# A change to a kernel

A Trainium2 kernel in raw Bass. Each change is traced through the code before it is run; then its result is given, and at the end why.

## The inputs

From the reference program:

~~~python
D_MODEL = 1024
BATCH = 1
SEQ = 256
DEPTH = 2
DEC_BATCH = 8
DEC_SEQ = 16
PAST_LEN = 512
CHUNK = 64
N_A = max(1, DEPTH // 2)
N_B = DEPTH - N_A
EPS = 1e-6
D_FF = 2816
PLE_DIM = 256
SSM_EXPAND = 2
D_INNER = SSM_EXPAND * D_MODEL
SSM_HEAD_DIM = 64
SSM_HEADS = D_INNER // SSM_HEAD_DIM
SSM_GROUPS = 4
SSM_HPG = SSM_HEADS // SSM_GROUPS
D_STATE = 128
CONV_W = 4
GN = SSM_GROUPS * D_STATE
CONV_DIM = D_INNER + 2 * GN
IN_A = D_INNER + CONV_DIM + SSM_HEADS
SSD_CHUNK = CHUNK
MLA_HEADS = 16
Q_LORA = 512
KV_LORA = 256
QK_NOPE = 64
QK_ROPE = 32
V_HEAD = 64
ROPE_BASE = 10000.0
ATTN_SCALE = (QK_NOPE + QK_ROPE) ** -0.5
Q_BLOCK = 128
kernel_name = 'yoco_ssd_mla_macaron_stream_step'
~~~

The reference program's inputs, by name, type and shape:

~~~text
x_prompt: float32 [1, 256, 1024]
x_sample: float32 [8, 16, 1024]
p_prompt: float32 [2, 1, 256, 256]
p_sample: float32 [2, 8, 16, 256]
state_conv: float32 [1, 8, 3, 3072]
state_ssm: float32 [1, 8, 32, 64, 128]
cache_kv_latent: float32 [8, 512, 256]
cache_k_rope: float32 [8, 512, 32]
ln_ffn1: float32 [2, 1024]
w1_gate: float32 [2, 1024, 2816]
w1_up: float32 [2, 1024, 2816]
w1_down: float32 [2, 2816, 1024]
ln_mix: float32 [2, 1024]
ln_ffn2: float32 [2, 1024]
w2_gate: float32 [2, 1024, 2816]
w2_up: float32 [2, 1024, 2816]
w2_down: float32 [2, 2816, 1024]
ln_ple: float32 [2, 1024]
w_ple_in: float32 [2, 256, 1024]
w_ple_gate: float32 [2, 1024, 1024]
a_in_proj: float32 [1, 1024, 5152]
a_conv_w: float32 [1, 4, 3072]
a_conv_b: float32 [1, 3072]
a_dt_bias: float32 [1, 32]
a_A_log: float32 [1, 32]
a_D: float32 [1, 32]
a_norm: float32 [1, 2048]
a_out_proj: float32 [1, 2048, 1024]
ln_kv: float32 [1024]
w_kv_a: float32 [1024, 288]
kv_norm: float32 [256]
kr_norm: float32 [32]
w_kv_b: float32 [256, 2048]
k_norm: float32 [64]
b_w_dq: float32 [1, 1024, 512]
b_q_norm: float32 [1, 512]
b_w_q_b: float32 [1, 512, 1536]
b_qn_nope: float32 [1, 64]
b_qn_rope: float32 [1, 32]
b_w_o: float32 [1, 1024, 1024]
~~~

## The kernel

This version passes the check below. Parts that the changes do not touch are left out, as marked.

~~~python
import concourse.bass as bass
from concourse import mybir
from contextlib import ExitStack
import numpy as np
F32 = mybir.dt.float32
F32R = mybir.dt.float32r
ALU = mybir.AluOpType
ACT = mybir.ActivationFunctionType
AX = mybir.AxisListType
P = 128
D_MODEL = 1024
SEQ, STREAMS, STEPS = 256, 8, 16
TOK = SEQ + STREAMS * STEPS
TT = TOK // P
KD = D_MODEL // P
# ... lines 16 to 24 left out
PAST = 512
KEYS = PAST + STEPS
MH, NOPE, ROPE, VH = 16, 64, 32, 64
QD = NOPE + ROPE
Q_LORA, KV_LORA = 512, 256
SCALE = (NOPE + ROPE) ** -0.5
# ... lines 31 to 37 left out
BASE, WIDTH = {}, []
# ... lines 39 to 57 left out
def build(nc, T):
    ctx = ExitStack()
    with ctx:
        def sb(name, shape, dt=F32, c=ctx):
            return c.enter_context(nc.sbuf_tensor(name, shape, dt))
        def sem(name):
            return ctx.enter_context(nc.semaphore(name))
        h = sb("h", [P, KD, TOK])
        xh = sb("xh", [P, KD, TOK], F32R)
        xl = sb("xl", [P, KD, TOK], F32R)
# ... lines 68 to 121 left out
            S = sb("S", [P, STREAMS, 512], F32, ssd)
# ... lines 123 to 134 left out
        with ExitStack() as mla:
# ... lines 136 to 138 left out
            Qs = sb("Qs", [P, STREAMS, MH, STEPS], F32, mla)
            with ExitStack() as split:
                wk = sb("wk", [P, 2, MH * NOPE], F32, split)
            wkl = sb("wkl", [P, 2, MH * NOPE], F32R, mla)
            wkh = sb("wkh", [P, 2, MH * NOPE], F32R, mla)
# ... lines 144 to 147 left out
            cTh = sb("cTh", [P, 2, 2, KEYS], F32R, mla)
# ... lines 149 to 151 left out
            krow = sb("krow", [P, TT, QD], F32, mla)
# ... lines 153 to 155 left out
            with ExitStack() as split:
                cTb = sb("cTb", [P, 2, 2, KEYS], F32, split)
            cTl = sb("cTl", [P, 2, 2, KEYS], F32R, mla)
            sq5 = sb("sq5", [P, 2, 512], F32, mla)
            rsn = sb("rsn", [P, MH], F32, mla)
            kn = sb("kn", [P, 2, 8 * QD], F32, mla)
            Pb = sb("Pb", [P, 2, 640], F32, mla)
            gq = sb("gq", [P, 3], F32, mla)
            sm = sb("sm", [P, 96], F32, mla)
# ... lines 165 to 182 left out
        rsT = std
        rsT2 = sqt
# ... lines 185 to 188 left out
        qgr = Pb[:, 0, 0:Q_LORA]
# ... lines 190 to 192 left out
        kraw = sq5[:, :, :].rearrange("p a c -> p (a c)")[0:3 * ROPE, 0:KEYS]
        def q_stack(b):
            return (xh if b < STREAMS // 2 else xl)[:, 2 * (b % 4):2 * (b % 4) + 2, SEQ:TOK]
        def k_stack(b):
            return wkh[0:3 * ROPE, b % 2, 0:KEYS]
# ... lines 198 to 204 left out
        filled = sem("filled")
# ... lines 206 to 295 left out
        rs_ev = sem("rs_ev")
        rs_st = sem("rs_st")
        rk_ld = [sem(f"rk_ld{i}") for i in range(2)]
        s_added = sem("s_added")
        cq_ready = sem("cq_ready")
        cq_std = sem("cq_std")
        cqn_ready = sem("cqn_ready")
        cq_turn_ps = sem("cq_turn_ps")
        cq_hi = sem("cq_hi")
        cq_lo = sem("cq_lo")
        q_sq = sem("q_sq")
        q_sum = sem("q_sum")
        q_std = sem("q_std")
        gq_ready = sem("gq_ready")
        qb_evac = sem("qb_evac")
        q_rows_ready = sem("q_rows_ready")
        q_turn_ps = sem("q_turn_ps")
        q_kept = sem("q_kept")
        w_ld = sem("w_ld")
        ex_ps = sem("ex_ps")
        key_sq = sem("key_sq")
        key_sum = sem("key_sum")
        key_std = sem("key_std")
        key_rows_ready = sem("key_rows_ready")
        key_turn_ps = sem("key_turn_ps")
        key_kept = sem("key_kept")
        vp_ps = sem("vp_ps")
        vp_ev = sem("vp_ev")
# ... lines 324 to 329 stand in the diff
        pt_ev = sem("pt_ev")
        po_ps = sem("po_ps")
        oh_ready = sem("oh_ready")
        ol_ready = sem("ol_ready")
        c_ld = [sem(f"c_ld{i}") for i in range(2)]
        rope_ld = sem("rope_ld")
        cn_ld = [sem(f"cn_ld{i}") for i in range(2)]
        sc_ps = sem("sc_ps")
        s_max_ready = sem("s_max_ready")
        s_exp_ready = sem("s_exp_ready")
        s_out_kept = sem("s_out_kept")
        s_head_ps = sem("s_head_ps")
        out_st = sem("out_st")
        mask_ld = sem("mask_ld")
        block = ctx.enter_context(nc.Block())
        MIX, PI, PG, KV, DQ, QB, WO = (BASE[x] for x in ("mix", "pi0", "pg0", "kv", "dq", "qb", "wo"))
        PIN_BANK, PG_BANK = (4, 5, 6, 0, 1, 2, 3, 4), (5, 6, 0, 1)
        KV_BANK = (2, 3, 5)
        ITEMS = 6
        EX_BANK = (0, 1, 4, 5)
        UNITS = 2 * STREAMS
        CRED = SLOTS
        IN_BANK = (6, 7, 1, 2, 6, 7, 6, 7, 6, 7)
        def in_block(g, b):
            return MIX + 1 + MIX_ORDER.index(("in", g, b))
        def out_block(g, b):
            return MIX + 1 + MIX_ORDER.index(("out", g, b))
        def f_bank(g, j):
# ... lines 358 to 364 left out
        def y_hi(g, k):
            return yh[:, k, :] if g < GROUPS - 1 else xh[:, 4 + k, :]
        def y_lo(g, k):
            return yl[:, k, :] if g < GROUPS - 1 else xl[:, 4 + k, :]
# ... lines 369 to 376 left out
        rs_rows = nc.dram_tensor("rs_rows", (STREAMS, MH, KEYS), F32, kind="Internal").ap()
        kr_rows = nc.dram_tensor("kr_rows", (ROPE, STREAMS * STEPS), F32, kind="Internal").ap()
        def rs_past(b0, b1, at, n):
            return bass.AP(rs_rows.tensor, b0 * MH * KEYS + at, [[KEYS, MH * (b1 - b0)], [1, n]])
        def rs_spread(u):
            return bass.AP(rs_rows.tensor, u * (MH // 2) * KEYS, [[KEYS, MH // 2], [0, STEPS], [1, KEYS]])
# ... lines 383 to 403 left out
        def _(pool):
            c = [KD]
            def step(ins):
                c[0] += 1
                ins.then_inc(sq_step, 1)
                pool.wait_ge(sq_step, c[0])
# ... lines 410 to 419 left out
            pool.memset(ones[:, :], 1.0).then_inc(filled, 1)
            pool.memset(xp[:, :, :], 0.0).then_inc(filled, 1)
# ... lines 422 to 429 left out
            pool.memset(Cm[:, :, :], 0.0).then_inc(filled, 1)
# ... lines 431 to 463 left out
            pool.memset(krow[:, :, :], 0.0).then_inc(filled, 1)
# ... lines 465 to 468 left out
            pool.dma_start(T["kr"], krow[:, :, NOPE:QD]).then_inc(out_st, 16)
# ... lines 470 to 475 left out
            pool.dma_start(wv[:], T["wv"]).then_inc(w_ld, 16)
            pool.wait_ge(gq_ready, 2)
            for e in range(4 * TT):
                t, H2, x, qr = e % TT, ROPE // 2, q_rope(e), q_rows(e)[:, :, NOPE:QD]
                xs_ = q_sin
                pool.wait_ge(qb_evac, e + 1)
                if e:
                    pool.wait_ge(q_rows_ready, e)
                pool.tensor_tensor(xs_, x, bc(sinr[:, t, :], (P, 4, ROPE), 1), ALU.mult)
                step(pool.tensor_tensor(qr, x, bc(cosr[:, t, :], (P, 4, ROPE), 1), ALU.mult))
                pool.tensor_tensor(qr[:, :, 0:H2], qr[:, :, 0:H2], xs_[:, :, H2:ROPE], ALU.subtract)
                pool.tensor_tensor(qr[:, :, H2:ROPE], qr[:, :, H2:ROPE], xs_[:, :, 0:H2], ALU.add).then_inc(q_rows_ready, 1)
            pool.wait_ge(out_st, 16 * 3)
            pool.wait_ge(cT_ready, 1)
            pool.dma_start(mk, T["mk"]).then_inc(mask_ld, 16)
            pool.dma_start(kr_rows, krT[NOPE:QD, SEQ:TOK]).then_inc(rope_ld, 16)
            pool.memset(Pb[:, :, KEYS:640], 0.0).then_inc(filled, 1)
            for b in range(STREAMS):
                if b >= 2:
                    pool.wait_ge(past_ps, 8 * (b - 1))
                pool.dma_start(cTb[:, b % 2, :, 0:PAST], T["cacheT"][b]).then_inc(c_ld[b % 2], 16)
                if b == 2:
                    pool.wait_ge(rs_ev, 1)
                    pool.dma_start(bass.AP(rs_rows.tensor, PAST, [[KEYS, MH], [MH * KEYS, STREAMS], [1, STEPS]]),
                                   rsT2[0:MH, P:2 * P]).then_inc(rs_st, 16)
                elif b == 3:
                    pool.wait_ge(stack_hi, 2)
# ... lines 503 to 511 stand in the diff
            def past_keys(b):
                if b < 2:
                    pool.wait_ge(past_ps, 8 * (STREAMS - 1 + b))
                    pool.dma_start(cTb[:, b, :, 0:PAST], T["cacheT"][b]).then_inc(c_ld[b], 16)
                else:
                    pool.wait_ge(qc_ps, 8)
                    pool.wait_ge(past_lo, STREAMS + b)
                    pool.dma_start(craw, T["cacheT"][b]).then_inc(c_ld[b % 2], 16)
            def past_rope(b):
                if b:
                    pool.wait_ge(stack_lo, 2 + b)
                else:
                    pool.wait_ge(rope_ld, 80)
                pool.dma_start(kraw[:, 0:PAST], T["krcT"][b]).then_inc(rope_ld, 16)
                pool.dma_start(kraw[:, PAST:KEYS], kr_spread(b)).then_inc(rope_ld, 16)
            def past_values(b):
                pool.wait_ge(po_ps, MH + 2 * max(b - 1, 0))
                pool.dma_start(cnat[:, b % 2], T["cache"][b]).then_inc(cn_ld[b % 2], 16)
                pool.dma_start(vnew[0:STEPS, b % 2, :], ckv[STEPS * b:STEPS * b + STEPS, 2, :]).then_inc(cn_ld[b % 2], 16)
            def past_rstd_rows(u):
                if u >= 2:
                    pool.wait_ge(s_added, u - 1)
# ... lines 534 to 539 stand in the diff
            past_rstd_rows(0)
            past_rstd_rows(1)
            pool.wait_ge(p_masked, MH)
            pool.memset(vnew, 0.0).then_inc(filled, 1)
            pool.wait_ge(filled, 6)
            past_values(0)
            past_values(1)
            pool.wait_ge(rs_ev, 3)
# ... lines 548 to 562 stand in the diff
            squares(6)
            pool.dma_start(praw, T["p"][1]).then_inc(p_ld, 16)
            squares(7)
            for k in range(KD):
                pool.wait_ge(h_new, 8 * NORMS + k + 1)
                pool.dma_start(T["y"][:, k, :], h[:, k, :]).then_inc(out_st, 16)
            pool.wait_ge(out_st, 16 * (3 + KD))
        @block.scalar
        def _(act):
            A = nc.scalar.activation
            c = [0]
            def step(ins):
                c[0] += 1
                ins.then_inc(act_chain, 1)
                act.wait_ge(act_chain, c[0])
            def hi_split(n, i=0):
                if n >= NBLK:
                    return
                r = n % SLOTS
                act.wait_ge(raw_loaded[r], i * 16 + 16 * (n // SLOTS + 1))
                act.wait_ge(blk, i * SLOTS + (n + 1))
                w = WIDTH[n]
                A(whi[:, r, 0:w], raw[:, r, 0:w], ACT.Copy).then_inc(hi_ready, 1)
            def norm_std(m):
                act.preload_act_table(ACT.Sqrt)
                act.wait_ge(ms_ready, m + (m < 5))
                A(std[:, :], bank[NORM_BANK[m]][:, 0:TOK], ACT.Sqrt, bias=EPS, scale=1.0 / D_MODEL).then_inc(std_ready, 1)
            def x_hi(m, k):
                act.wait_ge(h_new, 8 * m + k + 1)
                A(xh[:, k, :], h[:, k, :], ACT.Copy, scale=gains[:, m, k:k + 1]).then_inc(xh_ready, 1)
            def gate_up(u, m=None):
                base = BASE[f"gu{u}"]
                def pair(i, n0, last=False):
                    for j in range(2):
# ... lines 597 to 603 left out
                        A(ah[:, i * 2 + (n0 // 2 + j), :], tu[:, j, :], ACT.Copy).then_inc(ah_ready, 1)
# ... lines 605 to 611 left out
            def down(u, m):
                for j in range(KD):
                    if u % 2 and j == KD - 2:
                        act.wait_ge(p_ld, 16 * (4 + u // 2))
                        A(phi[:, :, :], praw, ACT.Copy).then_inc(ph_ready, 1)
# ... lines 617 to 619 left out
            def kx_hi(k):
                act.wait_ge(h_new, 32 + k + 1)
                A(kxh[:, k, :], h[:, k, :], ACT.Copy, scale=gains[:, NORMS, k:k + 1]).then_inc(kxh_ready, 1)
            def ple_act(l, m):
                for i in range(2):
# ... lines 625 to 629 left out
                    for jj in range(4):
                        A(pin[:, 4 * i + jj, :], bank[PIN_BANK[4 * i + jj]][:, 0:TOK], ACT.Copy).then_inc(pin_ready, 1)
# ... lines 632 to 638 left out
            for r in range(AHEAD):
                act.wait_ge(raw_loaded[r], 16)
                A(whi[:, r, 0:WIDTH[r]], raw[:, r, 0:WIDTH[r]], ACT.Copy).then_inc(hi_ready, 1)
# ... lines 642 to 660 left out
            def in_proj(g, b):
# ... lines 662 to 664 left out
                if b < 6:
                    ch = channels(g, b)
                    step(A(samp(xp[:, s, :])[:, :, 0:3], cstate[:, ch, :].rearrange("p (s t) -> p s t", t=3), ACT.Copy))
                    act.wait_ge(in_evac, 10 * g + b + 1)
                    A(cy[:, s, 0:CW], xp[:, s, 0:CW], ACT.Identity, bias=cw[:, ch, CONV_W:CONV_W + 1],
                      scale=cw[:, ch, 0:1]).then_inc(c0_ready, 1)
                    A(cout[:, ch, 0:3], xp[:, s, SEQ:SEQ + 3], ACT.Copy)
                    A(cout[:, ch, 3:27].rearrange("p (s t) -> p s t", t=3), samp(xp[:, s, :])[:, :, STEPS:STEPS + 3],
                      ACT.Copy).then_inc(cout_ready, 1)
# ... lines 674 to 677 left out
            def dt_exps():
# ... lines 679 to 681 left out
                A(dv[3], dv[2], ACT.Exp, scale=-1.0).then_inc(dt_act, 1)
                act.wait_ge(dt_dve, 2)
                A(dv[5], dv[4], ACT.Ln).then_inc(dt_act, 1)
            def decay_exps():
                act.wait_ge(ac_ps, 1)
                A(acsT[:, :], bank[4][0:HEADS, 0:TOK], ACT.Copy)
# ... lines 688 to 692 left out
            def seg_diff(g, t):
                act.wait_ge(seg_ld[t], 16 * (g + 1))
                for hh in range(HPG):
                    v = seg[:, t, tiles(hh)]
                    ins = A(v, v, ACT.Relu, bias=acs[:, t, HPG * g + hh:HPG * g + hh + 1], scale=-1.0)
                step(ins)
            def seg_exps(g):
                for t in range(TT):
                    A(seg[:, t, :], seg[:, t, :], ACT.Exp, scale=-1.0).then_inc(decay_ready, 1)
# ... lines 702 to 704 left out
            def y_split(g, i):
                act.wait_ge(y_ready, 4 * g + i + 1)
                A(y_hi(g, i), zs[:, i, :], ACT.Copy, scale=ang[:, 4 * g + i:4 * g + i + 1]).then_inc(yh_ready, 1)
# ... lines 708 to 760 left out
            A(std[:, :], bank[4][:, 0:TOK], ACT.Sqrt, bias=EPS, scale=1.0 / D_INNER).then_inc(y_std, 1)
# ... lines 762 to 780 left out
            def token_std(m, x):
                act.wait_ge(rt_ps, x + 1)
                A(rows[:, x, :], bank[4][:, 0:TT], ACT.Sqrt, bias=EPS, scale=1.0 / D_MODEL).then_inc(row_std, 1)
# ... lines 784 to 788 left out
            for t in range(TT):
# ... lines 790 to 792 left out
                A(rsc[:, t, 2:3], rsc[:, t, 0:1], ACT.Sqrt, bias=EPS, scale=1.0 / KV_LORA)
                A(rsc[:, t, 3:4], rsc[:, t, 1:2], ACT.Sqrt, bias=EPS, scale=1.0 / ROPE).then_inc(kv_std, 1)
            gate_up(2)
            act.wait_ge(cT_ps, 1)
            for k in range(2):
                A(cT[:, k, :], bank[5 + k][:, 0:TOK], ACT.Copy)
            A(krT[0:QD, :], bank[4][0:QD, 0:TOK], ACT.Copy).then_inc(cT_ready, 1)
# ... lines 800 to 803 left out
            for t in range(TT):
                act.wait_ge(cq_ready, t + 1)
                step(A(sq5[:, 0, :], cqr[:, t, :], ACT.Square, accum_out=rsc[:, t, 0:1]))
                A(rsc[:, t, 2:3], rsc[:, t, 0:1], ACT.Sqrt, bias=EPS, scale=1.0 / Q_LORA).then_inc(cq_std, 1)
            act.wait_ge(cq_turn_ps, 1)
            for k in range(4):
                A(xh[:, k, :], bank[4 + k][:, 0:TOK], ACT.Copy).then_inc(cq_hi, 1)
# ... lines 811 to 816 left out
            def q_evac(e):
                cg, t = divmod(e, TT)
                act.wait_ge(q_turn_ps, e + 1)
                src = bank[6 + e % 2][0:QD, :].rearrange("p (h t) -> p h t", h=4)
                if t < 2:
                    A(Qp[0:QD, 4 * cg:4 * cg + 4, tiles(t)], src, ACT.Copy, scale=gq[0:QD, 2:3]).then_inc(q_kept, 1)
                else:
                    A(Qs[0:QD, :, 4 * cg:4 * cg + 4, :],
                      bank[6 + e % 2][0:QD, :].rearrange("p (h b q) -> p b h q", h=4, q=STEPS),
                      ACT.Copy, scale=gq[0:QD, 2:3]).then_inc(q_kept, 1)
            act.wait_ge(gq_ready, 1)
            for cg in range(4):
# ... lines 829 to 831 left out
                for t in range(TT):
# ... lines 833 to 839 left out
                    A(sm[:, o + 8:o + 12], sm[:, o:o + 4], ACT.Sqrt, bias=EPS, scale=1.0 / NOPE)
                    A(sm[:, o + 12:o + 16], sm[:, o + 4:o + 8], ACT.Sqrt, bias=EPS, scale=1.0 / ROPE).then_inc(q_std, 1)
# ... lines 842 to 853 left out
            def key_evac(w):
                t, g = divmod(w, 2)
                act.wait_ge(key_turn_ps, w + 1)
                for x in range(2):
                    last = A(Kp[0:QD, 8 * g + 4 * x:8 * g + 4 * x + 4, tiles(t)],
                             bank[2 + x][0:QD, :].rearrange("p (h t) -> p h t", h=4), ACT.Copy)
                last.then_inc(key_kept, 1)
            key_square(0)
            for w in range(ITEMS):
# ... lines 863 to 866 left out
                A(sm[:, o + 8:o + 16], sm[:, o:o + 8], ACT.Sqrt, bias=EPS, scale=1.0 / NOPE).then_inc(key_std, 1)
# ... lines 868 to 870 left out
            for k in range(2):
                A(wkh[:, k, :], wk[:, k, :], ACT.Copy).then_inc(wk_hi, 1)
            for v in range(4):
                act.wait_ge(vp_ps, v + 1)
                A(Vp[:, v // 2, 512 * (v % 2):512 * (v % 2) + 512], bank[4 + v][:, :], ACT.Copy).then_inc(vp_ev, 1)
            def past_split(b):
                act.wait_ge(c_ld[b % 2], 16 * (b // 2 + 1))
                A(cTh[:, b % 2, :, 0:PAST], cTb[:, b % 2, :, 0:PAST], ACT.Copy).then_inc(past_hi, 1)
# ... lines 879 to 885 left out
            def p_exp(x):
                s, o = x % 2, 48 + 8 * (x % 2)
                act.wait_ge(p_max_ready, x + 1)
                A(Pb[:, s, 0:128], Pb[:, s, 0:128], ACT.Exp, bias=sm[:, o + 2:o + 3], scale=SCALE, accum_out=sm[:, o + 4:o + 5])
                A(Pb[:, s, 128:384], Pb[:, s, 128:384], ACT.Exp, bias=sm[:, o + 3:o + 4], scale=SCALE,
                  accum_out=sm[:, o + 5:o + 6]).then_inc(p_exp_ready, 1)
# ... lines 892 to 894 left out
            for x in range(MH):
# ... lines 896 to 899 left out
                if x == 1:
                    act.wait_ge(rs_turn_ps, 1)
                    A(rsT2[0:MH, P:2 * P], bank[2][0:MH, 0:P], ACT.Copy).then_inc(rs_ev, 1)
                act.wait_ge(pt_ps, x + 1)
                A(PT[:, 0:384], bank[6][:, 0:384], ACT.Copy).then_inc(pt_ev, 1)
                if x in (2, 4):
                    y = (xh, xl)[x // 4]
                    act.wait_ge(q_kept, 12)
                    A(y[NOPE:QD, :, SEQ:TOK], Qs[NOPE:QD, 2 * x - 4:2 * x, :, :].rearrange("p b h q -> p (b h q)").rearrange(
                        "p (k c) -> p k c", k=KD), ACT.Copy).then_inc(stack_hi, 1)
                if x == MH - 2:
                    act.wait_ge(past_sum, 48)
                    A(ksq[:, :, 0:6], ksq[:, :, 0:6], ACT.Sqrt, bias=EPS, scale=1.0 / NOPE).then_inc(past_std, 1)
                if x == MH - 1:
                    act.wait_ge(rs_turn_ps, 2)
                    A(rsT[0:6 * MH, :], bank[2][0:6 * MH, 0:3 * P], ACT.Copy)
                    A(rsT2[0:6 * MH, 0:P], bank[2][0:6 * MH, 3 * P:4 * P], ACT.Copy).then_inc(rs_ev, 1)
# ... lines 917 to 920 left out
                if x % 2:
                    act.wait_ge(po_ps, x + 1)
                    A(xh[:, x // 2, 0:SEQ], bank[7 if x // 2 % 2 else 3][:, 0:SEQ], ACT.Copy).then_inc(oh_ready, 1)
            def keys_split(b):
                s = b % 2
                act.wait_ge(c_ld[s], 16 * (STREAMS // 2 + b // 2 + 1))
                if b >= 2:
                    act.wait_ge(sc_ps, 2 * b - 2)
                A(cTh[:, s, :, 0:PAST], craw if b >= 2 else cTb[:, s, :, 0:PAST], ACT.Copy)
                A(cTh[:, s, :, PAST:KEYS], cT[:, :, SEQ + STEPS * b:SEQ + STEPS * b + STEPS], ACT.Copy).then_inc(past_hi, 1)
                act.wait_ge(rope_ld, 80 + 32 * (b + 1))
                A(k_stack(b), kraw, ACT.Copy).then_inc(stack_hi, 1)
            act.wait_ge(past_sum, 8 * STREAMS)
            A(ksq[:, :, 6:8], ksq[:, :, 6:8], ACT.Sqrt, bias=EPS, scale=1.0 / NOPE).then_inc(past_std, 1)
            keys_split(0)
            for j in range(8):
                act.wait_ge(qc_ps, j + 1)
                for k in range(2):
                    ins = A(QCh[:, k, :, 2 * j:2 * j + 2, :],
                            bank[j % 4][:, tiles(k, 2 * P)].rearrange("p (h b q) -> p b h q", h=2, b=STREAMS), ACT.Copy)
                ins.then_inc(qc_hi, 1)
            act.preload_act_table(ACT.Exp)
            act.wait_ge(rs_turn_ps, 3)
            act.wait_ge(rs_st, 16 * 3)
            A(rsT[0:2 * MH, :], bank[4][0:2 * MH, 0:3 * P], ACT.Copy)
            A(rsT2[0:2 * MH, 0:P], bank[4][0:2 * MH, 3 * P:4 * P], ACT.Copy).then_inc(rs_ev, 1)
            def s_exp(u):
                s, o = u % 2, 64 + 8 * (u % 2)
# ... lines 949 to 954 stand in the diff
                if g == 0 and b >= 2:
                    act.wait_ge(po_ps, MH + 2 * b - 2)
                A(PTs[:, b % 2, 0:4, tiles(g)], bank[6].rearrange("p (k q) -> p k q", k=4), ACT.Copy)
                A(PTs[:, b % 2, 4, tiles(g)], bank[0][:, 0:P], ACT.Copy).then_inc(pt_ev, 1)
            def s_latent(n):
                b, k = divmod(n, 2)
                act.wait_ge(po_ps, MH + n + 1)
# ... lines 962 to 973 stand in the diff
            act.wait_ge(sc_ps, UNITS)
            for b in range(AHEAD):
                hi_split(WO + b)
            for n in range(UNITS - 2, UNITS):
                s_latent(n)
            for x in range(MH // 2):
                act.wait_ge(s_head_ps, x + 1)
                A(xh[:, x, SEQ:TOK], bank[x % 2][:, 0:P], ACT.Copy).then_inc(oh_ready, 1)
            for b in range(8):
                hi_split(WO + b + 3)
            act.wait_ge(blk, CRED + WO + 8)
            for k in range(KD):
                x_hi(6, k)
            gate_up(3, 6)
            down(3, 7)
            ple_act(1, 7)
        @block.vector
        def _(dve):
            V = nc.vector
            c = [0]
            def step(ins):
                c[0] += 1
                ins.then_inc(dve_chain, 1)
                dve.wait_ge(dve_chain, c[0])
            def lo_split(n, i=0):
                if n >= NBLK:
                    return
# ... lines 1001 to 1004 left out
            def norm_rstd(m):
                dve.wait_ge(std_ready, m + (m < 5))
                V.reciprocal(rstd[:, m % 2, :], std[:, :]).then_inc(rstd_ready, 1)
                dve.wait_ge(rstd_ready, m + (m < 5))
            def x_lo(m, k):
                dve.wait_ge(xh_ready, 8 * m + k + 1)
                V.scalar_tensor_tensor(out=xl[:, k, :], in0=h[:, k, :], scalar=gains[:, m, k:k + 1],
                                       in1=xh[:, k, :].bitcast(F32), op0=ALU.mult, op1=ALU.subtract).then_inc(xl_ready, 1)
# ... lines 1013 to 1096 left out
            dve.wait_ge(filled, 2)
# ... lines 1098 to 1126 left out
            def dt_step(i):
# ... lines 1128 to 1130 left out
                if i == 0:
# ... lines 1132 to 1134 left out
                    step(V.reciprocal(dv[6], dv[4]))
# ... lines 1136 to 1155 left out
            def b_rows(g):
# ... lines 1157 to 1160 left out
                dve.wait_ge(filled, 3)
# ... lines 1162 to 1254 left out
            for g in range(GROUPS):
# ... lines 1256 to 1272 left out
                elif not last:
# ... lines 1274 to 1310 left out
            step(V.reciprocal(rstd[:, 0, :], std[:, :]))
# ... lines 1312 to 1342 left out
            def token_rows(x):
                dve.wait_ge(row_std, x + 1)
                V.reciprocal(rows[:, x, :], rows[:, x, :]).then_inc(rows_ready, 1)
# ... lines 1346 to 1355 left out
            dve.wait_ge(filled, 4)
            for t in range(TT):
                dve.wait_ge(kv_std, t + 1)
                step(V.reciprocal(rsc[:, t, 4:6], rsc[:, t, 2:4]))
# ... lines 1360 to 1364 left out
                kr = krow[:, t, NOPE:QD]
# ... lines 1366 to 1378 left out
            for t in range(TT):
                dve.wait_ge(cq_std, t + 1)
                step(V.reciprocal(rsc[:, t, 4:5], rsc[:, t, 2:3]))
# ... lines 1382 to 1387 left out
            for k in range(4):
                dve.wait_ge(cq_hi, k + 1)
                V.tensor_tensor(xl[:, k, :], bank[4 + k][:, 0:TOK], xh[:, k, :].bitcast(F32), ALU.subtract).then_inc(cq_lo, 1)
            def q_sums(e):
# ... lines 1392 to 1394 left out
                V.reduce_sum(sm[:, o:o + 4], v[:, :, 0:NOPE], axis=AX.X)
                V.reduce_sum(sm[:, o + 4:o + 8], v[:, :, NOPE:QD], axis=AX.X).then_inc(q_sum, 1)
            for cg in range(4):
# ... lines 1398 to 1400 left out
                for t in range(TT):
# ... lines 1402 to 1408 left out
                    step(V.reciprocal(sm[:, o + 16:o + 24], sm[:, o + 8:o + 16]))
# ... lines 1410 to 1415 left out
                    V.tensor_tensor(x, src[:, :, NOPE:QD], bc(sm[:, o + 20:o + 24], (P, 4, ROPE), 2), ALU.mult)
                    V.tensor_tensor(q[:, :, 0:NOPE], src[:, :, 0:NOPE], bc(sm[:, o + 16:o + 20], (P, 4, NOPE), 2),
# ... lines 1418 to 1420 left out
            def key_sums(w):
                o = 48 + 24 * (w % 2)
                dve.wait_ge(key_sq, w + 1)
                V.reduce_sum(sm[:, o:o + 8], sq5[:, w % 2, :].rearrange("p (h d) -> p h d", h=8), axis=AX.X).then_inc(key_sum, 1)
            key_sums(0)
            for w in range(ITEMS):
# ... lines 1427 to 1430 left out
                if w >= 4:
                    V.reciprocal(rsn[:, 8 * (w - 4):8 * (w - 4) + 8], sm[:, o + 8:o + 16]).then_inc(key_rows_ready, 1)
                    continue
                step(V.reciprocal(sm[:, o + 16:o + 24], sm[:, o + 8:o + 16]))
# ... lines 1435 to 1440 left out
                V.tensor_copy(kv_[:, :, NOPE:QD], bc(krow[:, w // 2, NOPE:QD], (P, 8, ROPE), 1))
                V.tensor_tensor(kv_[:, :, 0:NOPE], src, bc(sm[:, o + 16:o + 24], (P, 8, NOPE), 2), ALU.mult).then_inc(key_rows_ready, 1)
# ... lines 1443 to 1454 left out
                             axis=AX.X).then_inc(past_sum, 1)
            def p_max(x):
                s, o = x % 2, 48 + 8 * (x % 2)
                dve.wait_ge(qk_ps, x + 1)
                if x >= 2:
                    dve.wait_ge(pt_ps, x - 1)
                V.tensor_tensor(Pb[:, s, 0:384], bank[4 + s][:, 0:384], mk, ALU.add).then_inc(p_masked, 1)
                dve.wait_ge(p_masked, x + 1)
                V.reduce_max(sm[:, o:o + 1], Pb[:, s, 0:128], axis=AX.X)
                step(V.reduce_max(sm[:, o + 1:o + 2], Pb[:, s, 128:384], axis=AX.X))
                V.tensor_scalar(sm[:, o + 2:o + 4], sm[:, o:o + 2], -SCALE, None, ALU.mult).then_inc(p_max_ready, 1)
            past_split(0)
            past_split(1)
            dve.wait_ge(mask_ld, 16)
            p_max(0)
            for x in range(MH):
                s, o = x % 2, 48 + 8 * (x % 2)
                if x + 1 < MH:
                    p_max(x + 1)
                dve.wait_ge(p_exp_ready, x + 1)
                step(V.reciprocal(sm[:, o + 6:o + 8], sm[:, o + 4:o + 6]))
                V.tensor_scalar(Pb[:, s, 0:128], Pb[:, s, 0:128], sm[:, o + 6:o + 7], None, ALU.mult)
                V.tensor_scalar(Pb[:, s, 128:384], Pb[:, s, 128:384], sm[:, o + 7:o + 8], None, ALU.mult).then_inc(p_ready, 1)
                for i in range(4):
                    past_sums(4 * x + i)
                    if i == 1 and x % 2 and 2 <= x // 2 + 1 < STREAMS:
                        past_split(x // 2 + 1)
# ... lines 1482 to 1492 stand in the diff
                    dve.wait_ge(oh_ready, x // 2 + 1)
                    V.tensor_tensor(xl[:, x // 2, 0:SEQ], bank[7 if x // 2 % 2 else 3][:, 0:SEQ],
                                    xh[:, x // 2, 0:SEQ].bitcast(F32), ALU.subtract).then_inc(ol_ready, 1)
            def keys_split(b):
                s = b % 2
                new = slice(SEQ + STEPS * b, SEQ + STEPS * b + STEPS)
                dve.wait_ge(past_hi, STREAMS + b + 1)
                V.tensor_tensor(cTl[:, s, :, 0:PAST], craw if b >= 2 else cTb[:, s, :, 0:PAST], cTh[:, s, :, 0:PAST].bitcast(F32),
                                ALU.subtract)
                V.tensor_tensor(cTl[:, s, :, PAST:KEYS], cT[:, :, new], cTh[:, s, :, PAST:KEYS].bitcast(F32),
                                ALU.subtract).then_inc(past_lo, 1)
                lo = slice(ROPE, 2 * ROPE)
                dve.wait_ge(stack_hi, 2 + b + 1)
                V.tensor_tensor(k_stack(b)[lo, :], kraw[lo, :], k_stack(b)[lo, :].bitcast(F32), ALU.subtract).then_inc(stack_lo, 1)
            dve.wait_ge(past_std, 2)
            V.reciprocal(ksq[:, :, 6:8], ksq[:, :, 6:8]).then_inc(past_rstd, 1)
            keys_split(0)
            for j in range(8):
                dve.wait_ge(qc_hi, j + 1)
                for k in range(2):
                    ins = V.tensor_tensor(QCl[:, k, :, 2 * j:2 * j + 2, :],
                                          bank[j % 4][:, tiles(k, 2 * P)].rearrange("p (h b q) -> p b h q", h=2, b=STREAMS),
                                          QCh[:, k, :, 2 * j:2 * j + 2, :].bitcast(F32), ALU.subtract)
                ins.then_inc(qc_ev, 1)
            def s_max(u):
                s, o = u % 2, 64 + 8 * (u % 2)
                p, r = (t[:, s, 0:KEYS].rearrange("p (a t) -> p a t", a=2) for t in (Pb, kn))
                dve.wait_ge(pt_ps, MH + max(u - 1, 0))
                dve.wait_ge(rk_ld[s], 16 * (u // 2 + 1))
                dve.wait_ge(sc_ps, u + 1)
                step(V.tensor_tensor(p, pair[1][:, :, 0:KEYS // 2], r, ALU.mult))
                V.tensor_tensor(p, p, pair[2][:, :, 0:KEYS // 2], ALU.add).then_inc(s_added, 1)
                dve.wait_ge(s_added, u + 1)
# ... lines 1526 to 1540 stand in the diff
            for x in range(MH // 2):
                dve.wait_ge(oh_ready, MH // 2 + x + 1)
                V.tensor_tensor(xl[:, x, SEQ:TOK], bank[x % 2][:, 0:P], xh[:, x, SEQ:TOK].bitcast(F32),
                                ALU.subtract).then_inc(ol_ready, 1)
            for b in range(8):
                lo_split(WO + b + 3)
                dve.wait_ge(blk, CRED + WO + b + 1)
                V.tensor_tensor(h[:, b, :], h[:, b, :], bank[2 + b % 4][:, 0:TOK], ALU.add).then_inc(h_new, 1)
            for k in range(KD):
                x_lo(6, k)
            gate_up(3, 6)
            down(3, 7)
            ple_dve(1, 7)
        @block.tensor
        def _(pe):
            M = nc.tensor.matmul
            def product(out, r, k0, k1, mh_, ml_, first, last):
                for k in range(k0, k1):
                    ws = slice(k * P, (k + 1) * P)
                    M(out, whi[:, r, ws], mh_(k), start=first and k == k0, stop=False)
                    M(out, whi[:, r, ws], ml_(k), start=False, stop=False)
                    ins = M(out, wlo[:, r, ws], mh_(k), start=False, stop=last and k == k1 - 1)
                return ins
            def row_product(out, r, w0, w, xh_, xl_, first, last):
                M(out, xh_, whi[:, r, w0:w0 + w], start=first, stop=False)
                M(out, xh_, wlo[:, r, w0:w0 + w], start=False, stop=False)
                return M(out, xl_, whi[:, r, w0:w0 + w], start=False, stop=last)
            def weights(n, i=0):
# ... lines 1569 to 1572 left out
            X = (lambda k: xh[:, k, :], lambda k: xl[:, k, :])
# ... lines 1574 to 1607 left out
            def ple_pe(l, m):
                pe.wait_ge(pl_ready, l + 1)
                for i in range(2):
                    n = BASE[f"pi{l}"] + i
                    weights(n)
                    for jj in range(4):
                        if i and jj == 3:
                            pe.wait_ge(pin_ready, 8 * l + 1)
                        elif i or jj == 3:
# ... lines 1617 to 1632 left out
            pe.wait_ge(filled, 1)
# ... lines 1634 to 1643 left out
            def in_proj(g, b):
# ... lines 1645 to 1648 left out
                elif g and b >= 2:
                    pe.wait_ge(y_evac, 4 * (g - 1) + b)
                elif g:
                    pe.wait_ge(in_evac, 10 * g - 1 + b)
                product(bank[IN_BANK[b]][:, 0:TOK], n % SLOTS, 0, KD, *X, True, True).then_inc(blk, 1)
            def out_proj(g, b):
                n = out_block(g, b)
                weights(n)
                for x in range(2):
# ... lines 1658 to 1660 left out
                    elif g == GROUPS - 2 and b >= 2:
# ... lines 1662 to 1739 left out
            def sample_states(g, r):
# ... lines 1741 to 1743 left out
                elif r == 1 and g == GROUPS - 1:
                    pe.wait_ge(in_evac, 10 * GROUPS)
                elif g == GROUPS - 1:
                    pe.wait_ge(state_ready, 8 * g + 4)
                elif r < 3:
# ... lines 1749 to 1756 left out
            for g in range(GROUPS):
# ... lines 1758 to 1772 left out
                elif not last:
# ... lines 1774 to 1777 left out
                elif not last:
# ... lines 1779 to 1836 left out
            for t in range(TT):
                for k in range(2):
                    nc.tensor.transpose(bank[5 + k][:, tiles(t)], ckv[:, t, tiles(k)], ident[:, :])
                ins = nc.tensor.transpose(bank[4][0:QD, tiles(t)], krow[:, t, :], ident[:, :])
            ins.then_inc(cT_ps, 1)
            down(2, 5)
            for b in range(4):
                weights(DQ + b)
                for kk in range(2):
                    k = 2 * b + kk
                    pe.wait_ge(xl_ready, 40 + k + 1)
                    for t in range(TT):
                        ins = row_product(bank[t][:, :], (DQ + b) % SLOTS, 512 * kk, 512, xh[:, k, tiles(t)],
                                          xl[:, k, tiles(t)], k == 0, k == KD - 1)
# ... lines 1851 to 1859 left out
            def q_transpose(e):
# ... lines 1861 to 1863 left out
                for hh in range(4):
                    ins = nc.tensor.transpose(bank[6 + e % 2][0:QD, tiles(hh)], q_rows(e)[:, hh, :], ident[:, :])
                ins.then_inc(q_turn_ps, 1)
            for cg in range(4):
                if cg >= 2:
                    pe.wait_ge(qb_evac, 3 * (cg - 1))
                for b in range(2):
                    n = QB + 2 * cg + b
                    weights(n)
                    for kk in range(2):
# ... lines 1874 to 1876 left out
                        for t in range(TT):
                            ins = row_product(bank[3 * (cg % 2) + t][:, 0:384], n % SLOTS, 384 * kk, 384, xh[:, k, tiles(t)],
                                              xl[:, k, tiles(t)], k == 0, k == 3)
# ... lines 1880 to 1882 left out
                    elif b == 1 and cg:
# ... lines 1884 to 1901 left out
            for w in range(ITEMS):
                if w + 3 < ITEMS:
                    expand(w + 3)
                if w < 4:
# ... lines 1906 to 1908 left out
                    for hh in range(8):
                        ins = nc.tensor.transpose(bank[2 + hh // 4][0:QD, tiles(hh % 4)], kn[:, w % 2, QD * hh:QD * hh + QD], ident[:, :])
# ... lines 1911 to 1920 left out
            def p_scores(x):
# ... lines 1922 to 1924 left out
                M(out[:, 0:128], Qp[0:QD, x, 0:128], Kp[0:QD, x, 0:128], start=True, stop=True)
                M(out[:, 128:384], Qp[0:QD, x, 128:256], Kp[0:QD, x, 0:256], start=True, stop=True).then_inc(qk_ps, 1)
            def rs_turn(out, b0, b1):
                for st in range(4):
                    ins = nc.tensor.transpose(out[0:MH * (b1 - b0), tiles(st)], ksq[:, st, b0:b1, :].rearrange("p b h -> p (b h)"),
# ... lines 1930 to 1946 left out
            for x in range(MH):
# ... lines 1948 to 1951 left out
                pe.wait_ge(p_ready, x + 1)
                for j in range(3):
                    ins = nc.tensor.transpose(bank[6][:, tiles(j)], Pb[:, x % 2, tiles(j)], ident[:, :])
                ins.then_inc(pt_ps, 1)
                past_expand(4 * x + 2)
                pe.wait_ge(pt_ev, x + 1)
                if x % 2 == 0 and x >= 4:
                    pe.wait_ge(ol_ready, x // 2 - 1)
                if x == 0:
                    nc.tensor.transpose(bank[2][0:MH, 0:P], rsn[:, :], ident[:, :]).then_inc(rs_turn_ps, 1)
                elif x == MH - 1:
                    pe.wait_ge(past_rstd, 3)
                    rs_turn(bank[2], 0, 6)
                o = bank[7 if x // 2 % 2 else 3][VH * (x % 2):VH * (x % 2) + VH, :]
                v0, v1 = (Vp[:, k, VH * x:VH * x + VH] for k in range(2))
                M(o[:, 0:128], v0, PT[:, 0:128], start=True, stop=True)
                M(o[:, 128:256], v0, PT[:, 128:256], start=True, stop=False)
                M(o[:, 128:256], v1, PT[:, 256:384], start=False, stop=True).then_inc(po_ps, 1)
                past_expand(4 * x + 3)
            pe.wait_ge(wkT_ld, 64)
            pe.wait_ge(ol_ready, MH // 2)
            pe.wait_ge(past_sq, 8 * STREAMS)
            for j in range(8):
                if j >= 4:
                    pe.wait_ge(qc_ev, j - 3)
                for k in range(2):
                    for hh in range(2):
                        x = 2 * j + hh
                        ins = M(bank[j % 4][:, tiles(2 * k + hh)], wkT[0:QD, x, tiles(k)], Qs[0:QD, :, x, :], start=True, stop=True)
                ins.then_inc(qc_ps, 1)
            pe.wait_ge(past_rstd, 4)
# ... lines 1983 to 1988 stand in the diff
                s = b % 2
                if g == 0:
                    pe.wait_ge(past_lo, STREAMS + b + 1)
                    pe.wait_ge(stack_lo, 2 + b + 1)
                if u:
                    pe.wait_ge(s_added, u)
                for a in range(2):
                    t, out = slice(264 * a, 264 * a + 264), pair[1][:, a, 0:264]
                    for k in range(2):
                        qh, ql = (q[:, k, b, 8 * g:8 * g + 8, :].rearrange("p h q -> p (h q)") for q in (QCh, QCl))
                        M(out, qh, cTh[:, s, k, t], start=k == 0, stop=False)
                        M(out, qh, cTl[:, s, k, t], start=False, stop=False)
                        M(out, ql, cTh[:, s, k, t], start=False, stop=k == 1)
                for a in range(2):
                    ins = M(pair[2][:, a, 0:264], q_stack(b)[0:3 * ROPE, g, :], k_stack(b)[:, 264 * a:264 * a + 264],
                            start=True, stop=True)
                ins.then_inc(sc_ps, 1)
            def s_values(n):
                b, c = divmod(n, 2)
                pe.wait_ge(pt_ev, MH + 2 * b + 2)
                pe.wait_ge(cn_ld[b % 2], 32 * (b // 2 + 1))
                if b:
                    pe.wait_ge(s_out_kept, n - 1)
                for j in range(5):
                    v = cnat[:, b % 2, j, tiles(c)] if j < 4 else vnew[:, b % 2, tiles(c)]
                    ins = M(bank[1 if c else 7][:, 0:256], v, PTs[:, b % 2, j, :], start=j == 0, stop=j == 4)
                ins.then_inc(po_ps, 1)
            s_scores(0)
            for u in range(UNITS):
# ... lines 2018 to 2021 left out
                pe.wait_ge(p_ready, MH + u + 1)
                pe.wait_ge(pt_ev, MH + u)
                for j in range(5):
                    ins = nc.tensor.transpose(bank[6][:, tiles(j)] if j < 4 else bank[0][:, 0:P], Pb[:, u % 2, tiles(j)], ident[:, :])
# ... lines 2026 to 2049 left out
def kernel(**inp):
    import concourse.bacc as bacc
    from concourse.bass_utils import run_bass_kernel_spmd
    A = {k: np.asarray(v) for k, v in inp.items()}
    f32 = np.float32
    stream = np.zeros((NBLK, P, 1024), f32)
    def put(stage, blocks, first=0):
        b0 = BASE[stage] + first
        for j, w in enumerate(blocks):
            stream[b0 + j, :, :w.shape[-1]] = w
# ... lines 2060 to 2123 left out
    pad = np.ones(P - NOPE, f32)
    arr["gq"] = np.stack([np.concatenate([A["b_qn_nope"][0], pad]), np.concatenate([A["k_norm"], pad])], 1)
    wkv = A["w_kv_b"].reshape(2, P, MH, NOPE + VH)
    arr["wk"] = wkv[..., :NOPE].transpose(1, 0, 2, 3).reshape(P, 2, -1)
    arr["wv"] = wkv[..., NOPE:].transpose(1, 0, 2, 3).reshape(P, 2, -1)
    arr["wkT"] = np.zeros((QD, MH, KV_LORA), f32)
    arr["wkT"][:NOPE] = A["w_kv_b"].reshape(KV_LORA, MH, NOPE + VH)[..., :NOPE].transpose(2, 1, 0)
# ... lines 2131 to 2161 left out
~~~

## The check

Each version is built for the chip and then run in the instruction-level simulator with its race detector on. The run must end, and the outputs must be finite and agree with the reference within bounds. A version can fail by a data race, a semaphore race, a deadlock, NaN or inf, wrong values, a read of memory that it has not written, or a refusal by the build. The simulator fills memory that was never written with NaN and refuses most reads of bytes that still belong to an earlier tile.

## Change 1, to the kernel above

~~~diff
--- before.py
+++ after.py
@@ -324,6 +324,7 @@
         qk_ps = sem("qk_ps")
         p_masked = sem("p_masked")
         p_max_ready = sem("p_max_ready")
+        p_sum_ready = sem("p_sum_ready")
         p_exp_ready = sem("p_exp_ready")
         p_ready = sem("p_ready")
         pt_ps = sem("pt_ps")
@@ -503,9 +504,6 @@
                     for x in (xh, xl):
                         for r in range(2):
                             pool.dma_start(x[ROPE * r:ROPE * r + ROPE, :, SEQ:TOK], x[NOPE:QD, :, SEQ:TOK]).then_inc(rope_ld, 16)
-            pool.wait_ge(rs_ev, 2)
-            pool.dma_start(rs_past(0, 6, 0, 3 * P), rsT[0:6 * MH, :]).then_inc(rs_st, 16)
-            pool.dma_start(rs_past(0, 6, 3 * P, P), rsT2[0:6 * MH, 0:P]).then_inc(rs_st, 16)
             for x in range(0, MH, MH // 4):
                 pool.wait_ge(qk_ps, x + MH // 4)
                 pool.dma_start(wkT[0:QD, x:x + MH // 4], T["wkT"][:, x:x + MH // 4]).then_inc(wkT_ld, 16)
@@ -534,6 +532,9 @@
                 pool.dma_start(kn[:, u % 2, 0:KEYS], rs_spread(u)).then_inc(rk_ld[u % 2], 16)
             past_keys(0)
             past_rope(0)
+            pool.wait_ge(rs_ev, 2)
+            pool.dma_start(rs_past(0, 6, 0, 3 * P), rsT[0:6 * MH, :]).then_inc(rs_st, 16)
+            pool.dma_start(rs_past(0, 6, 3 * P, P), rsT2[0:6 * MH, 0:P]).then_inc(rs_st, 16)
             past_keys(1)
             pool.wait_ge(rs_st, 16 * 3)
             pool.wait_ge(past_sum, 8 * STREAMS)
@@ -548,15 +549,17 @@
             pool.dma_start(rs_past(6, 8, 0, 3 * P), rsT[0:2 * MH, :]).then_inc(rs_st, 16)
             pool.dma_start(rs_past(6, 8, 3 * P, P), rsT2[0:2 * MH, 0:P]).then_inc(rs_st, 16)
             past_rope(1)
+            past_keys(2)
+            past_rope(2)
             for u in range(2, UNITS):
-                b = u // 2 + 1
-                if u % 2 == 0 and b < STREAMS:
-                    past_keys(b)
-                    past_rope(b)
+                b = u // 2
                 if u == 12:
                     pool.wait_ge(rs_st, 16 * 5)
                 past_rstd_rows(u)
-                if u % 2 and b < STREAMS:
+                if u % 2 == 0 and b + 2 < STREAMS:
+                    past_keys(b + 2)
+                    past_rope(b + 2)
+                if u % 2 and b >= 2:
                     past_values(b)
             pool.wait_ge(cn_ld[1], 32 * 4)
             pool.wait_ge(cn_ld[1], 16 * 4)
@@ -949,6 +952,10 @@
                 act.wait_ge(s_max_ready, u + 1)
                 A(Pb[:, s, 0:KEYS], Pb[:, s, 0:KEYS], ACT.Exp, bias=sm[:, o + 2:o + 3], scale=SCALE,
                   accum_out=sm[:, o + 4:o + 5]).then_inc(s_exp_ready, 1)
+            def s_scale(u):
+                s, o = u % 2, 64 + 8 * (u % 2)
+                act.wait_ge(p_sum_ready, u + 1)
+                A(Pb[:, s, 0:KEYS], Pb[:, s, 0:KEYS], ACT.Copy, scale=sm[:, o + 5:o + 6]).then_inc(p_ready, 1)
             def s_turned(u):
                 b, g = divmod(u, 2)
                 act.wait_ge(pt_ps, MH + u + 1)
@@ -962,12 +969,14 @@
                 A(OL[:, k, b, :, :], bank[1 if k else 7][:, 0:256].rearrange("p (h q) -> p h q", h=MH),
                   ACT.Copy).then_inc(s_out_kept, 1)
             s_exp(0)
+            s_scale(0)
             keys_split(1)
             for u in range(UNITS):
                 if u >= 2:
                     s_latent(u - 2)
                 if u + 1 < UNITS:
                     s_exp(u + 1)
+                    s_scale(u + 1)
                 s_turned(u)
                 if u % 2 == 0 and 2 <= u // 2 + 2 < STREAMS:
                     keys_split(u // 2 + 2)
@@ -1482,11 +1491,11 @@
                     if x == MH - 2 and i < 3:
                         dve.wait_ge(past_std, 1)
                         V.reciprocal(ksq[:, :, 2 * i:2 * i + 2], ksq[:, :, 2 * i:2 * i + 2]).then_inc(past_rstd, 1)
-                    if x == 6 and i in (1, 3):
-                        y = (xh, xl)[i // 2]
+                    if x in (6, 8) and i == 1:
+                        y, b0 = ((xh, 0), (xl, 4))[x // 8]
                         dve.wait_ge(rope_ld, 80)
                         V.tensor_tensor(y[NOPE:QD, :, SEQ:TOK],
-                                        Qs[NOPE:QD, 4 * (i // 2):4 * (i // 2) + 4, :, :].rearrange("p b h q -> p (b h q)").rearrange(
+                                        Qs[NOPE:QD, b0:b0 + 4, :, :].rearrange("p b h q -> p (b h q)").rearrange(
                                             "p (k c) -> p k c", k=KD), y[NOPE:QD, :, SEQ:TOK].bitcast(F32),
                                         ALU.subtract).then_inc(stack_lo, 1)
                 if x % 2:
@@ -1526,15 +1535,15 @@
                 step(V.reduce_max(sm[:, o:o + 1], Pb[:, s, 0:KEYS], axis=AX.X))
                 V.tensor_scalar(sm[:, o + 2:o + 3], sm[:, o:o + 1], -SCALE, None, ALU.mult).then_inc(s_max_ready, 1)
             s_max(0)
-            keys_split(1)
             for u in range(UNITS):
                 s, o = u % 2, 64 + 8 * (u % 2)
                 dve.wait_ge(s_exp_ready, u + 1)
-                step(V.reciprocal(sm[:, o + 5:o + 6], sm[:, o + 4:o + 5]))
-                V.tensor_scalar(Pb[:, s, 0:KEYS], Pb[:, s, 0:KEYS], sm[:, o + 5:o + 6], None, ALU.mult).then_inc(p_ready, 1)
+                V.reciprocal(sm[:, o + 5:o + 6], sm[:, o + 4:o + 5]).then_inc(p_sum_ready, 1)
                 if u + 1 < UNITS:
                     s_max(u + 1)
-                if u % 2 == 0 and 2 <= u // 2 + 2 < STREAMS:
+                if u == 0:
+                    keys_split(1)
+                elif u % 2 and u // 2 + 2 < STREAMS:
                     keys_split(u // 2 + 2)
             for b in range(AHEAD):
                 lo_split(WO + b)
@@ -1983,6 +1992,7 @@
             rs_turn(bank[4], 6, 8)
             pe.wait_ge(stack_lo, 2)
             pe.wait_ge(qc_ev, 8)
+            pe.wait_ge(filled, 5)
             pe.wait_ge(rs_ev, 3)
             def s_scores(u):
                 b, g = divmod(u, 2)
~~~

### Trace

1. The diff, hunk by hunk.
 - A new semaphore `p_sum_ready`.
 - Pool: the `rs_ev >= 2` wait and two `rs_past(0, 6, ...)` stores move from before the `wkT` loads to after `past_rope(0)`.
 - Pool: `past_keys(2)` and `past_rope(2)` leave the `u` loop. The loop now loads keys for b+2 after `past_rstd_rows(u)`, and values for b on odd `u`.
 - ACT: new `s_scale` multiplies `Pb[:, s, 0:KEYS]` by `sm[:, o+5]` and increments `p_ready`. It follows `s_exp`.
 - DVE: the low rope stacks split between x=6 (`xh`) and x=8 (`xl`).
 - DVE: the reciprocal increments `p_sum_ready`, the scaling is gone, and `keys_split` moves to u=0 and odd `u`.
 - PE: `filled >= 5` is added before the streamed scores.

2. Are the `wkT` loads unguarded without the `rs_ev` wait? Each still has `pool.wait_ge(qk_ps, x + MH // 4)` and fills heads x..x+3. The alias of `wkT` is left out, but this per-head release matches per-head operands such as `Kp` or `Qp`, which `p_scores` reads before `qk_ps`. The reader waits `wkT_ld >= 64`. No printed line shows a conflict.

3. Can `past_keys(0)` and `past_rope(0)`, no longer behind `rs_ev >= 2`, overwrite live bytes? `past_keys(0)` waits `past_ps >= 56`, so stream 6, last in `cTb` slot 0, has been expanded. `past_rope(0)` writes `kraw`, part of `sq5`. Could the past squares sit in `sq5`? That code is left out. In the old order, `past_expand(63)` came after `rs_turn(bank[2], 0, 6)` on PE, and `rs_ev` 2 did not cover it, so square 63 in `sq5` would already have raced with `kraw`. The `past_sum >= 64` wait stands instead before the first write of `kn`, pointing to `kn` as their place. `rope_ld >= 80` is five DMAs (one `kr_rows`, four stack copies), and later increments are issued only after that wait.

4. The moved stores: `rs_ev` 2 comes from ACT at x=15, needing `rs_turn_ps` 2, `past_rstd` 3 and `past_sum` 48. None needs a Pool action placed after the stores. `rs_st >= 48` still precedes `past_rstd_rows(0)`. ACT overwrites `rsT` only after `act.wait_ge(rs_st, 16 * 3)`, and stores four and five wait `rs_ev` 3. The count stays unambiguous.

5. Stack split: x=6 gives index 0, `xh`, b0=0; x=8 gives index 1, `xl`, b0=4. ACT's high parts use the same buffers with streams 0:4 and 4:8. Two `stack_lo` increments remain, so `2 + b + 1` still counts.

6. `s_scale` data. ACT's exp increments `s_exp_ready`; DVE waits for it, writes `sm[o+5]` and increments `p_sum_ready`; ACT waits for u+1. That chain orders both the scalar and ACT's own re-read of `Pb`. ACT Copy with a per-partition scale is already used in `q_evac`. PE transposes after `p_ready >= MH+u+1`. The next writer of the slot, `s_max(u+2)`, waits `pt_ps >= MH+u+1`, which covers that transpose. `sm[o+5]` is rewritten by reciprocal u+2, after the same chain. `sm[o+4]` is overwritten by exp u+2, after `p_sum_ready` u+1 was waited for.

7. `p_ready` has two incrementing engines. DVE's sixteen are seen by PE at `p_ready >= 16`; ACT then waits `po_ps >= 16` in its x loop before `s_scale(0)`. The increments are ordered.

8. First trips for deadlock. DVE: `s_max(0)`, reciprocal 0, `s_max(1)`, `keys_split(1)`. ACT: exp 0, scale 0, `keys_split(1)`, exp 1, scale 1. `s_max(1)` needs `sc_ps` 2, `pt_ps` 16 and `rk_ld[1]` 16, all independent of the split. ACT's split needs `c_ld[1]` 80 and `rope_ld` 144; Pool issues `past_rope(1)` after `stack_lo` 3, from `keys_split(0)`. DVE's split needs `past_hi` 10 and `stack_hi` 4, which ACT gave before exp 1. Scale 1 then gets reciprocal 1. Nothing circular.

9. Pool's next part: `past_keys(2)` waits `past_lo` 10 and `past_rope(2)` waits `stack_lo` 4, both from DVE `keys_split(1)`, before `s_max(2)`. Then `past_rstd_rows(2)` waits `s_added` 1 and feeds `rk_ld[0]` 32 for `s_max(2)`. At u=2, `past_keys(3)` needs `past_lo` 11 from DVE `keys_split(2)` at u=1, which follows `s_max(2)`. That split needs ACT's at the end of u=0: `sc_ps` 2, `c_ld[0]` 96, `rope_ld` 176, all available. `past_rstd_rows(3)` then serves `s_max(3)` at DVE u=2.

10. A middle trip, b=5. Pool u=6 issues rows 6, then waits `past_lo` 13 from DVE `keys_split(4)` at u=5, after `s_max(6)` used those rows. ACT `keys_split(5)` at u=6 waits `sc_ps >= 8`, both units of stream 3, so slot 1 is free. DVE does its half at u=7, after ACT's iteration 6, so `s_scale(8)` is not stuck behind it. Last: b=7 at Pool u=10, ACT u=10, DVE u=11.

11. Values: Pool u=5 loads stream 2 after `po_ps >= 18`, so slot 0 is free. Stream 7 at u=15 waits `po_ps >= 28`. `s_values(4)` needs `pt_ev` 22 anyway, and `s_values(1)` does not depend on `s_max(6)`. The call sites of `s_values` are left out; ACT's `s_latent(u - 2)` bounds them. `u == 12` still waits `rs_st` 80 before stream 6 rows.

12. `filled` 5 is the `Pb[:, :, KEYS:640]` memset, after ones, `xp`, `Cm` and `krow`; vnew is the sixth. The wait covers the padded part of transpose tile 4 and is met early in Pool's program.

13. Weighing: no value, count or order is seen to break. The riskiest new access is ACT's in-place scale of `Pb`, closed by `act.wait_ge(p_sum_ready, u + 1)` with DVE's `dve.wait_ge(s_exp_ready, u + 1)`. What remains is aliasing in unseen lines (`wkT`, `kraw`) for the earlier loads. A pass is forecast.

Verdict before the run: it passes the check (chance of passing: 79 in 100).

### Result

The version passed the check. It also gave the right result on a Trainium2 chip.

## Why change 1 passed

A near version failed with a data race:

~~~text
RaceCondition: Single-core race (core 0)
READ(Pb) without proper synchronization with prior op WRITE(Pb) which is Pool instruction #199, but this READ is only synchronized with Pool instructions through #196.
Prior Instruction I-495 :  PL Memset out=[dt.float32@Pb_set+528:[[1280, 128], [640, 2], [1, 112]]] mode=Const constant=0  update:S[filled]++1
Current Instruction I-11699 :  PE Matmult out=[dt.float32@pair0_set:[[1024, 128], [1, 128]]] in=[dt.float32@ident_set:[[128, 128], [1, 128]], dt.float32@Pb_set+512:[[1280, 128], [1, 128]]] start_tensor_calc=True stop_tensor_calc=True is_transpose=True tile_size=(128, 128) tile_position=(0, 0)  update:S[pt_ps]++1
~~~

From that version to this one:

~~~diff
--- before.py
+++ after.py
@@ -1993,4 +1993,5 @@
             pe.wait_ge(stack_lo, 2)
             pe.wait_ge(qc_ev, 8)
+            pe.wait_ge(filled, 5)
             pe.wait_ge(rs_ev, 3)
             def s_scores(u):
~~~

The place most easily broken is the padding of the streamed probabilities. Pool runs `pool.memset(Pb[:, :, KEYS:640], 0.0).then_inc(filled, 1)`, and PE's fifth transpose tile reads columns 512 to 639, of which 528 to 639 come from that memset. The rule, shown by the message and the code: PE's read needs a wait chain that covers the memset's completion.

Before the change that chain was indirect. DVE ran `keys_split(1)` before scaling unit 0. That split needs `stack_hi` 4, hence `rope_ld` 144 on ACT, hence `past_rope(1)`, which Pool issues only after `pool.wait_ge(filled, 6)`. So `p_ready` 17 implied that all six memsets were complete.

Now ACT's `s_scale(0)` raises `p_ready` to 17 before either engine's `keys_split(1)`, and the chain is gone. `pe.wait_ge(filled, 5)` replaces it: `ones`, `xp`, `Cm`, `krow` and this memset are the first five increments.

Without that line, the near version reported PE's transpose I-11699, at `Pb_set+512`, unsynchronized with Memset I-495, at `Pb_set+528`. The added wait is the whole difference between the two versions.

The trace in hindsight. Step 12 decided it: it identifies "the `Pb[:, :, KEYS:640]` memset" as the fifth increment and says the wait covers the padded part of tile 4. It did not say why the wait had become necessary: moving `keys_split(1)` behind the first `p_ready` removed the old chain through `filled` 6. Step 13 named the in-place scale of `Pb` as riskiest, whereas the near version broke at the padding.

Step 2 guessed at the `wkT` alias, and step 3 inferred where the past squares lie; both rested on left-out lines. The simulator pass and the correct chip result show no failure from either, though the layout itself remains unprinted.

To carry over. When scaling moves to another engine and a split moves behind the first ready signal, list what the old wait implied transitively, including padding memsets, and check that the consumer still waits on each writer's completion.
